# A change to a kernel

A Trainium2 kernel in Tile for eight cores. Each change is traced through the code before it is run; then its result is given, and at the end why.

## The inputs

From the reference program:

~~~python
D_MODEL = 1024
BATCH = 1
SEQ = 512
DEPTH = 1
N_HEADS_A = 8
HEAD_DIM = 64
N_KV_GROUPS = 2
Q_PER_GROUP = N_HEADS_A // N_KV_GROUPS
D_ATTN = N_HEADS_A * HEAD_DIM
D_KV = N_KV_GROUPS * HEAD_DIM
CMP_BLOCK = 32
CMP_STRIDE = 16
CMP_HIDDEN = 256
SLC_BLOCK = 64
N_SELECT = 16
N_LOCAL = 2
WINDOW = 512
Q_CHUNK = 128
ATTN_SCALE = HEAD_DIM ** -0.5
NEG = -1e30
FORCE_SCORE = 1e4
D_RNN = D_MODEL
N_RNN_BLOCKS = 16
RNN_BLOCK = D_RNN // N_RNN_BLOCKS
CONV_WIDTH = 4
LRU_C = 8.0
D_FF = 4 * D_MODEL
EPS = 1e-6
IN_SIZES = (D_ATTN, D_KV, D_KV, D_KV, D_KV, D_KV, D_KV, N_HEADS_A * 3, D_RNN, D_RNN, D_MODEL, D_MODEL)
IN_SPLITS = tuple(int(v) for v in np.cumsum(IN_SIZES)[:-1])
D_IN = int(sum(IN_SIZES))
kernel_name = "hybrid_nsa_rglru_gated_block"
~~~

The reference program's inputs, by name, type and shape, before any split over the cores:

~~~text
x: bfloat16 [1, 512, 1024]
norm1_w: bfloat16 [1, 1024]
w_in: bfloat16 [1, 1024, 5400]
cmp_pos_k: bfloat16 [1, 32, 64]
cmp_pos_v: bfloat16 [1, 32, 64]
cmp_k_w1: bfloat16 [1, 2048, 256]
cmp_k_w2: bfloat16 [1, 256, 64]
cmp_v_w1: bfloat16 [1, 2048, 256]
cmp_v_w2: bfloat16 [1, 256, 64]
conv_w: bfloat16 [1, 4, 1024]
conv_b: bfloat16 [1, 1024]
lru_w_a: bfloat16 [1, 16, 64, 64]
lru_b_a: bfloat16 [1, 1024]
lru_w_i: bfloat16 [1, 16, 64, 64]
lru_b_i: bfloat16 [1, 1024]
lru_lambda: bfloat16 [1, 1024]
w_up_attn: bfloat16 [1, 512, 1024]
w_up_rnn: bfloat16 [1, 1024, 1024]
w_out: bfloat16 [1, 1024, 1024]
norm2_w: bfloat16 [1, 1024]
mlp_w1: bfloat16 [1, 1024, 4096]
mlp_w2: bfloat16 [1, 4096, 1024]
final_norm_w: bfloat16 [1024]
~~~

## The kernel

This version passes the check below.

~~~python
import concourse.bass as bass
import concourse.tile as tile
from concourse import mybir
ALL = ("core_a", "core_b", "hbm")
BF = mybir.dt.bfloat16
F32 = mybir.dt.float32
AF = mybir.ActivationFunctionType
OP = mybir.AluOpType
AX = mybir.AxisListType
NEG = -1e30
EPS = 1e-6
GROUPS = [list(range(8))]
def input_shard_spec():
    return {
        "conv_w": (None, None, ALL),
        "conv_b": (None, ALL),
        "lru_w_a": (None, ALL, None, None),
        "lru_b_a": (None, ALL),
        "lru_w_i": (None, ALL, None, None),
        "lru_b_i": (None, ALL),
        "lru_lambda": (None, ALL),
        "cmp_k_w1": (None, None, ("core_b", "hbm")),
        "cmp_v_w1": (None, None, ("core_b", "hbm")),
        "w_up_attn": (None, None, ALL),
        "w_up_rnn": (None, None, ALL),
        "mlp_w1": (None, None, ALL),
        "mlp_w2": (None, ALL, None),
    }
def kernel(tc, ins, outs):
    nc = tc.nc
    x, out = ins["x"][0], outs[0][0]
    w_in = ins["w_in"][0]
    pid = nc.sync.partition_id()
    grp = pid // 4
    ET = mybir.EngineType
    ordered = {ET.PE, ET.DVE, ET.Activation, ET.Pool, ET.SP}
    with tc.sbuf_pool(name="sb", bufs=1) as sb, tc.psum_pool(name="ps", bufs=1) as psp, tc.manual_schedule(engines=ordered):
        def T(name, shape, dt=BF, tag=None):
            return sb.tile(shape, dt, name=name, tag=tag or name)
        nbuf = {"z": 3, "s": 3, "o": 2}
        def ps(tag, shape=(128, 512), dt=F32):
            return psp.tile(list(shape), dt, name=tag, tag=tag, bufs=nbuf[tag])
        mm = nc.tensor.matmul
        act = nc.scalar.activation
        vts = nc.vector.tensor_scalar
        vtt = nc.vector.tensor_tensor
        stt = nc.vector.scalar_tensor_tensor
        nc.scalar.preload_act_table_set("natural_log_exp_and_others")
        ident = T("ident", [128, 128])
        nc.gpsimd.memset(ident[:], 1.0)
        nc.gpsimd.affine_select(ident[:], ident[:], pattern=[[-1, 128]], compare_op=OP.is_equal, fill=0.0, base=0, channel_multiplier=1)
        powc = T("powc", [128, 1], F32)
        nc.vector.memset(powc[:], -0.5)
        xt = T("xt", [128, 4, 1024], tag="B")
        for i in range(4):
            nc.sync.dma_start(out=xt[:, i, :], in_=x[i * 128:(i + 1) * 128, :])
        vecs = T("vecs", [24, 128])
        for i, t in enumerate((ins["norm1_w"][0], ins["norm2_w"][0], ins["final_norm_w"][:])):
            nc.scalar.dma_start(out=vecs[8 * i:8 * i + 8, :], in_=t.rearrange("(a b) -> a b", b=128))
        vecb = T("vecb", [32, 136])
        nc.gpsimd.dma_start(out=vecb[0:4, 0:128], in_=ins["conv_w"][0])
        for i, k in enumerate(("conv_b", "lru_b_a", "lru_b_i", "lru_lambda")):
            nc.gpsimd.dma_start(out=vecb[4 + i:5 + i, 0:128], in_=ins[k][:, :])
        pos = T("pos", [32, 128])
        nc.gpsimd.dma_start(out=pos[:, 0:64], in_=ins["cmp_pos_k"][0])
        nc.gpsimd.dma_start(out=pos[:, 64:128], in_=ins["cmp_pos_v"][0])
        def wload(dst, col, n):
            nc.sync.dma_start(out=dst, in_=w_in[:, bass.ds(col, n)].rearrange("(j p) c -> p j c", p=128))
        wqk = T("wqk", [128, 8, 2, 64])
        wload(wqk[:, :, 1, :], pid * 128 - grp * 448 + 768, 64)
        wload(wqk[:, :, 0, :], pid * 64, 64)
        wxr = T("wxr", [128, 8, 128])
        wload(wxr[:], pid * 128 + 1304, 128)
        wc = T("wc", [128, 8, 2, 64])
        wload(wc[:, :, 0, :], grp * 64 + 512, 64)
        wload(wc[:, :, 1, :], grp * 64 + 640, 64)
        wgr = T("wgr", [128, 8, 128])
        wload(wgr[:], pid * 128 + 2328, 128)
        cw1 = T("cw1", [128, 32, 64])
        wg3 = T("wg3", [128, 8, 3])
        wga = T("wga", [128, 8, 128])
        wgb = T("wgb", [128, 8, 128])
        xo = T("xo", [64, 1024])
        wua = T("wua", [128, 8, 128])
        wua_src = ins["w_up_attn"][0].rearrange("(h d) c -> d h c", d=64)
        wur = T("wur", [128, 8, 128])
        wo = T("wo", [128, 8, 1024])
        w1 = T("w1", [128, 8, 512])
        w2 = T("w2", [128, 4, 1024])
        def gate(dst, src):
            nc.vector.tensor_copy(dst, src)
        cw2k = T("cw2k", [128, 4, 128])
        cw2v = T("cw2v", [128, 4, 64])
        wa = T("wa", [128, 128])
        wi = T("wi", [128, 128])
        nc.vector.memset(wa[:], 0.0)
        nc.vector.memset(wi[:], 0.0)
        nc.vector.memset(cw2k[:], 0.0)
        nc.vector.memset(cw2v[:], 0.0)
        for t, k in ((wa, "lru_w_a"), (wi, "lru_w_i")):
            nc.gpsimd.dma_start(out=t[0:64, 0:64], in_=ins[k][0, 0])
            nc.gpsimd.dma_start(out=t[64:128, 64:128], in_=ins[k][0, 1])
        nc.gpsimd.dma_start(out=cw2k[0:64, :, 0:64], in_=ins["cmp_k_w2"][0].rearrange("(j p) c -> p j c", p=64))
        nc.gpsimd.dma_start(out=cw2v[64:128, :, :], in_=ins["cmp_v_w2"][0].rearrange("(j p) c -> p j c", p=64))
        onesd = T("onesd", [128, 128])
        nc.vector.memset(onesd[:], 1.0 / 1024.0)
        g4 = (nc.vector.partition_id() // 4) * 4
        xr = T("xr", [128, 515])
        nc.vector.memset(xr[:, 0:3], 0.0)
        hg = T("hg", [128, 32])
        nc.vector.memset(hg[:], 0.0)
        kcT = T("kcT", [128, 128])
        nc.vector.memset(kcT[:, 32:128], 0.0)
        vecp = ps("s", [128, 24], BF)
        nc.tensor.transpose(vecp[:], vecs[:], ident[0:24, 0:24])
        vec = T("vec", [128, 24], F32)
        nc.vector.tensor_copy(vec[:], vecp[:])
        n1w, n2w, fw = vec[:, 0:8], vec[:, 8:16], vec[:, 16:24]
        junk = T("junk", [128, 1024], tag="gel")
        ssq = T("ssq", [128, 4], F32)
        rstd = T("rstd", [128, 4], F32)
        xnT = T("xnT", [128, 8, 512])
        for h in range(2):
            for i in (2 * h, 2 * h + 1):
                act(junk[:], xt[:, i, :], AF.Square, accum_out=ssq[:, i:i + 1])
            for j2 in range(4):
                tp = ps("z" if j2 % 2 else "s", [128, 2, 256], BF)
                for e in range(2):
                    for i in range(2):
                        j = 2 * j2 + e
                        nc.tensor.transpose(tp[:, e, i * 128:(i + 1) * 128], xt[:, 2 * h + i, j * 128:(j + 1) * 128], ident[:])
                for e in range(2):
                    j = 2 * j2 + e
                    d = xnT[:, j, 256 * h:256 * h + 256]
                    if e == 1 and h == 1 and j2 == 3:
                        act(d, tp[:, e, :], AF.Copy, scale=n1w[:, j:j + 1])
                    else:
                        nc.vector.tensor_scalar_mul(d, tp[:, e, :], n1w[:, j:j + 1])
        msq = T("msq", [128, 4], F32)
        vts(msq[:], ssq[:], 1.0 / 1024.0, EPS, op0=OP.mult, op1=OP.add)
        nc.gpsimd.tensor_tensor(rstd[:], msq[:], powc[:, 0:1].to_broadcast([128, 4]), op=OP.pow)
        rhi, rlo = T("rhi", [128, 4]), T("rlo", [128, 4])
        nc.vector.tensor_copy(rhi[:], rstd[:])
        vtt(rlo[:], rstd[:], rhi[:], op=OP.subtract)
        rb = T("rb", [128, 512], F32)
        def row_broadcast():
            rbp = ps("s")
            for i in range(4):
                for n, r in enumerate((rhi, rlo)):
                    mm(rbp[:, 128 * i:128 * i + 128], lhsT=r[:, i:i + 1].to_broadcast([128, 128]), rhs=ident[:], start=(n == 0), stop=(n == 1))
            nc.scalar.copy(rb[:], rbp[:])
        def proj(lhs, tag="z"):
            p = ps(tag)
            for j in range(8):
                mm(p[:], lhsT=lhs(j), rhs=xnT[:, j, :], start=(j == 0), stop=(j == 7))
            return p
        def exchange(dst, src, **pattern):
            with tc.collective(replica_groups=GROUPS, shared_outs=[dst], sems=1) as cc:
                (recv,) = cc.sems
                inc = cc.remote_dma_broadcast_einops(dst, src, remote_sem=recv, **pattern)
                cc.wait_inc(recv, inc, acquire=[dst])
        GATHER = dict(repeat="R p f -> S p R f")
        SCATTER = dict(rearrange="R p S f -> S p R f")
        def gelu_x2(dst, xin, sq, inner, th):
            act(sq, xin, AF.Square)
            vts(sq, sq, 0.044715, 1.0, op0=OP.mult, op1=OP.add)
            vtt(inner, xin, sq, op=OP.mult)
            r = act(th, inner, AF.Tanh, scale=0.7978845608028654)
            stt(dst, in0=th, scalar=1.0, in1=xin, op0=OP.add, op1=OP.mult)
            return r
        qkp = ps("z")
        for h in range(2):
            for j in range(8):
                mm(qkp[:, 256 * h:256 * h + 256], lhsT=wqk[:, j, :, :], rhs=xnT[:, j, 256 * h:256 * h + 256], start=(j == 0), stop=(j == 7))
        row_broadcast()
        qT = T("qT", [128, 512])
        vtt(qT[:], qkp[:], rb[:], op=OP.mult)
        kvA = T("kvA", [64, 8, 512], tag="D")
        exchange(kvA[:], qT[64:128, :], **GATHER)
        gate(cw1[:, 0, 0:1], qT[:, 0:1])
        for lo, k in ((0, "cmp_k_w1"), (64, "cmp_v_w1")):
            nc.sync.dma_start(out=cw1[lo:lo + 64, :, :], in_=ins[k][0].rearrange("(a d) h -> d a h", d=64))
        wload(wg3[:], pid * 3 + 1280, 3)
        wload(wga[:], pid * 128 + 3352, 128)
        wload(wgb[:], pid * 128 + 4376, 128)
        vecq = ps("s", [128, 64], BF)
        nc.tensor.transpose(vecq[:, 0:8], vecb[0:8, 0:128], ident[0:8, 0:8])
        nc.tensor.transpose(vecq[:, 32:64], pos[:], ident[0:32, 0:32])
        xrp = proj(lambda j: wxr[:, j, :])
        vecc = T("vecc", [128, 8], F32)
        nc.vector.tensor_copy(vecc[:], vecq[:, 0:8])
        posT = T("posT", [128, 32])
        nc.vector.tensor_copy(posT[:], vecq[:, 32:64])
        cvw, cvb, ba, bi, lam = vecc[:, 0:4], vecc[:, 4:5], vecc[:, 5:6], vecc[:, 6:7], vecc[:, 7:8]
        cvd = T("cvd", [128, 4, 128])
        vtt(cvd[:], ident[:].unsqueeze(1).to_broadcast([128, 4, 128]), cvw.unsqueeze(2).to_broadcast([128, 4, 128]), op=OP.mult)
        sp8 = T("sp8", [128, 6], F32)
        nc.vector.tensor_scalar_mul(sp8[:, 0:1], lam, -1.0)
        vtt(sp8[:, 1:2], lam, sp8[:, 0:1], op=OP.min)
        act(sp8[:, 2:3], sp8[:, 1:2], AF.Exp)
        act(sp8[:, 3:4], sp8[:, 2:3], AF.Ln, bias=1.0)
        nc.scalar.preload_act_table_set("exp_and_others")
        vtt(xr[:, 3:515], xrp[:], rb[:], op=OP.mult)
        stt(sp8[:, 4:5], in0=sp8[:, 0:1], scalar=0.0, in1=sp8[:, 3:4], op0=OP.max, op1=OP.add)
        nc.vector.tensor_scalar_mul(sp8[:, 5:6], sp8[:, 4:5], -4.0)
        nc.vector.tensor_scalar_mul(sp8[:, 4:5], sp8[:, 4:5], 4.0)
        cpos, cneg = sp8[:, 4:5], sp8[:, 5:6]
        hb = T("hb", [128, 2], F32)
        nc.vector.tensor_scalar_mul(hb[:, 0:1], ba, 0.5)
        nc.vector.tensor_scalar_mul(hb[:, 1:2], bi, 0.5)
        cp = proj(lambda j: wc[:, j, :, :])
        xcp = ps("z")
        for i in range(4):
            mm(xcp[:], lhsT=cvd[:, i, :], rhs=xr[:, i:i + 512], start=(i == 0), stop=(i == 3))
        kcvc = T("kcvc", [128, 512])
        vtt(kcvc[:], cp[:], rb[:], op=OP.mult)
        xcb = T("xcb", [128, 512])
        act(xcb[:], xcp[:], AF.Identity, bias=cvb)
        kb = T("kb", [128, 31, 32])
        for hf in range(2):
            vtt(kb[:, :, hf * 16:hf * 16 + 16],
                kcvc[:, hf * 16:hf * 16 + 496].rearrange("p (n s) -> p n s", s=16),
                posT[:, hf * 16:hf * 16 + 16].unsqueeze(1).to_broadcast([128, 31, 16]), op=OP.add)
        mk = T("mk", [128, 128])
        nc.gpsimd.memset(mk[:], 0.0)
        nc.gpsimd.affine_select(mk[:], mk[:], pattern=[[-1, 128]], compare_op=OP.is_ge, fill=NEG, base=0, channel_multiplier=1)
        mt = T("mt", [128, 128])
        nc.gpsimd.memset(mt[:], 0.0)
        nc.gpsimd.affine_select(mt[:], mt[:], pattern=[[1, 128]], compare_op=OP.is_ge, fill=NEG, base=0, channel_multiplier=-1)
        kT = [T("ks", [128, 512]), T("kw", [128, 512])]
        vaug = T("vaug", [128, 4, 2, 65])
        hgl = T("hgl", [128, 4, 128])
        vcaug = T("vcaug", [128, 65])
        nc.gpsimd.memset(kT[0][64:128, :], 0.0)
        nc.gpsimd.memset(kT[1][64:128, :], 0.0)
        nc.gpsimd.memset(vaug[:, :, :, 64:65], 1.0)
        nc.gpsimd.memset(hgl[:], 0.0)
        nc.gpsimd.memset(vcaug[:, 64:65], 1.0)
        mtc = T("mtc", [128, 512])
        nc.gpsimd.memset(mtc[:], 0.0)
        nc.gpsimd.affine_select(mtc[:], mtc[:], pattern=[[1, 512]], compare_op=OP.is_ge, fill=NEG, base=-31, channel_multiplier=-16)
        mkc = T("mkc", [128, 4, 31])
        nc.gpsimd.memset(mkc[:], 0.0)
        nc.gpsimd.affine_select(mkc[:], mkc[:], pattern=[[128, 4], [-16, 31]], compare_op=OP.is_ge, fill=NEG, base=-31, channel_multiplier=1)
        grp_ = proj(lambda j: wgr[:, j, :])
        rp, ip = ps("z"), ps("z")
        mm(rp[:], lhsT=wa[:], rhs=xcb[:], start=True, stop=True)
        mm(ip[:], lhsT=wi[:], rhs=xcb[:], start=True, stop=True)
        tr, ti_ = T("tr", [128, 512], F32), T("ti", [128, 512], F32)
        u, av, bv = T("u", [128, 512], F32), T("av", [128, 512], F32), T("bv", [128, 512], F32)
        act(tr[:], rp[:], AF.Tanh, scale=0.5, bias=hb[:, 0:1])
        act(av[:], tr[:], AF.Exp, scale=cneg, bias=cneg)
        act(u[:], tr[:], AF.Tanh, scale=cpos, bias=cpos)
        act(ti_[:], ip[:], AF.Tanh, scale=0.5, bias=hb[:, 1:2])
        gr, g1, g2, g3 = (T(n, [128, 512], F32, tag=n) for n in ("gr", "g1", "g2", "g3"))
        gel = T("gel", [128, 512], F32)
        vtt(gr[:], grp_[:], rb[:], op=OP.mult)
        for a in range(2):
            nc.vector.tensor_copy(kT[a][0:64, :], kvA[:, bass.ds(g4 + 2 * a, 1), :].squeeze(1))
        vd = T("vd", [128, 512])
        for a in range(2):
            nc.vector.tensor_copy(vd[64 * a:64 * a + 64, :], kvA[:, bass.ds(g4 + 2 * a + 1, 1), :].squeeze(1))
        for lo in (0, 64):
            nc.sync.dma_start(out=wua[lo:lo + 64, :, :], in_=wua_src)
        nc.sync.dma_start(out=wur[:], in_=ins["w_up_rnn"][0].rearrange("(j p) c -> p j c", p=128))
        for c in range(2):
            nc.sync.dma_start(out=xo[32 * c:32 * c + 32, :], in_=x[bass.ds(pid * 32 + 256 * c, 32), :])
        negm = T("negm", [128, 3, 4])
        scm = T("scm", [128, 4, 31], F32)
        acc = T("acc", [128, 4, 64], F32)
        att = T("att", [128, 4, 64])
        attT = [T("attT0", [128, 128]), T("attT1", [128, 128])]
        den = T("den", [128, 2, 3, 2], F32)
        def row_max(a, qi):
            nk = 128 * (qi + 1)
            sp = ps("s")
            mm(sp[:, 0:nk], lhsT=qT[:, qi * 128:(qi + 1) * 128], rhs=kT[a][:, 0:nk], start=True, stop=False)
            mm(sp[:, nk - 128:nk], lhsT=ident[:], rhs=mk[:], start=False, stop=True)
            nc.vector.tensor_reduce(negm[:, a, qi:qi + 1], sp[:, 0:nk], axis=AX.X, op=OP.max, negate=True)
        def minus_max(dst, a, q0, q1, stop):
            for qi in range(q0 // 128, q1 // 128):
                o = qi * 128 - q0
                mm(dst[:, o:o + 128], lhsT=negm[:, a, qi:qi + 1].to_broadcast([128, 128]), rhs=ident[:], start=False, stop=stop and o + q0 + 128 == q1)
        hk, hv = ps("o", [128, 31]), ps("o", [128, 31])
        for a in range(32):
            for t, lo in ((hk, 0), (hv, 64)):
                mm(t[lo:lo + 64, :], lhsT=cw1[lo:lo + 64, a, :], rhs=kb[lo:lo + 64, :, a], start=(a == 0), stop=(a == 31), tile_position=(lo, lo))
        hx = T("hx", [128, 31], F32)
        nc.vector.tensor_copy(hx[0:64, :], hk[0:64, :])
        nc.vector.tensor_copy(hx[64:128, :], hv[64:128, :])
        hsq, hin, hth = (T(n, [128, 31], F32) for n in ("hsq", "hin", "hth"))
        gelu_x2(hg[:, 0:31], hx[:], hsq[:], hin[:], hth[:])
        hgA = T("hgA", [128, 8, 32])
        exchange(hgA[:], hg[:], **GATHER)
        vtp = ps("s", [128, 4, 128], BF)
        for i in range(4):
            nc.tensor.transpose(vtp[:, i, :], vd[:, 128 * i:128 * i + 128], ident[:])
        act(bv[:], av[:], AF.Square)
        nc.scalar.copy(vaug[:, :, :, 0:64], vtp[:].rearrange("p i (a d) -> p i a d", a=2))
        act(g1[:], gr[:], AF.Square)
        nc.scalar.preload_act_table_set("sqrt_and_others")
        for a in range(2):
            row_max(a, 0)
        stt(u[:], in0=bv[:], scalar=1.0, in1=u[:], op0=OP.add, op1=OP.mult)
        act(bv[:], u[:], AF.Sqrt, scale=0.25)
        nc.scalar.preload_act_table_set("exp_and_others")
        stt(ti_[:], in0=ti_[:], scalar=1.0, in1=xcb[:], op0=OP.add, op1=OP.mult)
        for a in range(2):
            row_max(a, 1)
        vts(g1[:], g1[:], 0.044715, 1.0, op0=OP.mult, op1=OP.add)
        vtt(g2[:], gr[:], g1[:], op=OP.mult)
        act(g3[:], g2[:], AF.Tanh, scale=0.7978845608028654)
        vtt(bv[:], bv[:], ti_[:], op=OP.mult)
        hs = T("hs", [128, 512], F32)
        rnT = [T("rnT0", [128, 256]), T("rnT1", [128, 256])]
        attA = [T(f"attA{c}", [128, 8, 128]) for c in range(2)]
        rnA = [T(f"rnA{c}", [128, 8, 256]) for c in range(2)]
        for c in range(2):
            sl = slice(256 * c, 256 * c + 256)
            nc.vector.tensor_tensor_scan(hs[:, sl], av[:, sl], bv[:, sl], 0.0 if c == 0 else hs[:, 255:256], op0=OP.mult, op1=OP.add)
            stt(gel[:, sl], in0=g3[:, sl], scalar=1.0, in1=gr[:, sl], op0=OP.add, op1=OP.mult)
            stt(rnT[c][:], in0=hs[:, sl], scalar=0.5, in1=gel[:, sl], op0=OP.mult, op1=OP.mult)
        exchange(rnA[0][:], rnT[0][:], **GATHER)
        exchange(rnA[1][:], rnT[1][:], **GATHER)
        gas, gbs = T("gas", [128, 512], F32), T("gbs", [128, 512], F32)
        gp = ps("s", [128, 4, 4])
        for i in range(4):
            for j in range(8):
                mm(gp[:, i, 0:3], lhsT=xnT[:, j, i * 128:(i + 1) * 128], rhs=wg3[:, j, :], start=(j == 0), stop=(j == 7))
        gt = T("gt", [128, 4, 3], F32)
        gates = T("gates", [128, 4, 3], F32)
        vtt(gt[:], gp[:, :, 0:3], rstd[:].unsqueeze(2).to_broadcast([128, 4, 3]), op=OP.mult)
        act(gt[:], gt[:], AF.Tanh, scale=0.5)
        vts(gates[:], gt[:], 0.5, 0.5, op0=OP.mult, op1=OP.add)
        gap = proj(lambda j: wga[:, j, :])
        nc.vector.tensor_copy(hgl[:, :, 0:32], hgA[:, bass.ds(g4, 4), :])
        gate(wo[:, 0, 0:1], hgl[:, 0, 0:1])
        for q in range(4):
            nc.sync.dma_start(out=wo[:, 2 * q:2 * q + 2, :], in_=ins["w_out"][0, 256 * q:256 * q + 256, :].rearrange("(j p) c -> p j c", p=128))
        kcp = ps("o", [128, 32])
        for i in range(4):
            mm(kcp[:], lhsT=cw2k[:, i, :], rhs=hgl[:, i, 0:32], start=(i == 0), stop=(i == 3))
        nc.vector.tensor_scalar_mul(kcT[:, 0:32], kcp[:], 0.5)
        vcp = ps("o", [128, 64])
        for i in range(4):
            mm(vcp[:], lhsT=hgl[:, i, :], rhs=cw2v[:, i, :], start=(i == 0), stop=(i == 3))
        nc.vector.tensor_scalar_mul(vcaug[:, 0:64], vcp[:], 0.5)
        def row_max_cmp():
            scp = ps("s", [128, 4, 32])
            for qi in range(4):
                mm(scp[:, qi, 0:31], lhsT=qT[:, qi * 128:(qi + 1) * 128], rhs=kcT[:, 0:31], start=True, stop=True)
            vtt(scm[:], scp[:, :, 0:31], mkc[:], op=OP.add)
            nc.vector.tensor_reduce(negm[:, 2, :], scm[:], axis=AX.X, op=OP.max, negate=True)
            nc.vector.tensor_scalar_min(negm[:, 2, :], negm[:, 2, :], 1e29)
        pT = {}
        def scores(c):
            q0, q1 = 256 * c, 256 * c + 256
            for a in range(2):
                for k0 in range(0, 2 * c + 2, 2):
                    st = ps("s")
                    p = T(f"pT{a}{c}{k0}", [128, 512])
                    off = 0
                    for kbi in (k0, k0 + 1):
                        lo = max(q0, kbi * 128)
                        n = q1 - lo
                        dg = kbi * 128 >= q0
                        mm(st[:, off:off + n], lhsT=kT[a][:, kbi * 128:kbi * 128 + 128], rhs=qT[:, lo:q1], start=True, stop=False)
                        if dg:
                            mm(st[:, off:off + 128], lhsT=ident[:], rhs=mt[:], start=False, stop=False)
                        minus_max(st[:, off:off + n], a, lo, q1, True)
                        pT[a, c, kbi] = (p, off, lo)
                        off += n
                    act(p[:, 0:off], st[:, 0:off], AF.Exp, scale=0.125)
        def scores_cmp(c):
            q0, q1 = 256 * c, 256 * c + 256
            stc = ps("s", [128, 256])
            mm(stc[:], lhsT=kcT[:], rhs=qT[:, q0:q1], start=True, stop=False)
            mm(stc[:], lhsT=ident[:], rhs=mtc[:, q0:q1], start=False, stop=False)
            minus_max(stc, 2, q0, q1, True)
            pTc = T(f"pTc{c}", [128, 256])
            act(pTc[:], stc[:], AF.Exp, scale=0.125)
            return pTc
        def values(c, o):
            for a in range(2):
                for i in range(2):
                    qi = 2 * c + i
                    for kbi in range(qi + 1):
                        p, off, lo = pT[a, c, kbi]
                        b = off + qi * 128 - lo
                        mm(o[:, a, i, :], lhsT=p[:, b:b + 128], rhs=vaug[:, kbi, a, :], start=(kbi == 0), stop=(kbi == qi))
        def values_cmp(c, o, pTc):
            for i in range(2):
                mm(o[:, 2, i, :], lhsT=pTc[:, i * 128:(i + 1) * 128], rhs=vcaug[:], start=True, stop=True)
        def combine(c, o):
            nc.vector.tensor_scalar_max(den[:, c], o[:, :, :, 64], 1e-20)
            nc.vector.reciprocal(den[:, c], den[:, c])
            for a, g in ((0, 1), (1, 2), (2, 0)):
                vtt(den[:, c, a, :], den[:, c, a, :], gates[:, 2 * c:2 * c + 2, g], op=OP.mult)
            for i in range(2):
                act(acc[:, 2 * c + i, :], o[:, 0, i, 0:64], AF.Copy, scale=den[:, c, 0, i:i + 1])
            for i in range(2):
                qi = 2 * c + i
                stt(acc[:, qi, :], in0=o[:, 1, i, 0:64], scalar=den[:, c, 1, i:i + 1], in1=acc[:, qi, :], op0=OP.mult, op1=OP.add)
            for i in range(2):
                qi = 2 * c + i
                stt(att[:, qi, :], in0=o[:, 2, i, 0:64], scalar=den[:, c, 2, i:i + 1], in1=acc[:, qi, :], op0=OP.mult, op1=OP.add)
        def transposed(c):
            atp = ps("s", [128, 128], BF)
            nc.tensor.transpose(atp[:], att[:, 2 * c:2 * c + 2, :], ident[:])
            nc.vector.tensor_copy(attT[c][:], atp[:])
            exchange(attA[c][:], attT[c][:], **GATHER)
        o0, o1 = ps("o", [128, 3, 2, 65]), ps("o", [128, 3, 2, 65])
        scores(0)
        row_max_cmp()
        values(0, o0)
        pTc = scores_cmp(0)
        for a in range(2):
            row_max(a, 2)
        values_cmp(0, o0, pTc)
        combine(0, o0)
        vtt(gas[:], gap[:], rb[:], op=OP.mult)
        act(gas[:], gas[:], AF.Tanh, scale=0.5)
        for a in range(2):
            row_max(a, 3)
        transposed(0)
        gbp = proj(lambda j: wgb[:, j, :])
        scores(1)
        pTc = scores_cmp(1)
        values(1, o1)
        values_cmp(1, o1, pTc)
        combine(1, o1)
        transposed(1)
        vtt(gbs[:], gbp[:], rb[:], op=OP.mult)
        act(gbs[:], gbs[:], AF.Tanh, scale=0.5)
        gate(w1[:, 0, 0:1], attA[0][:, 0, 0:1])
        for q in range(2):
            nc.sync.dma_start(out=w1[:, 4 * q:4 * q + 4, :], in_=ins["mlp_w1"][0, 512 * q:512 * q + 512, :].rearrange("(j p) c -> p j c", p=128))
        for q in range(2):
            nc.sync.dma_start(out=w2[:, 2 * q:2 * q + 2, :], in_=ins["mlp_w2"][0, 256 * q:256 * q + 256, :].rearrange("(j p) c -> p j c", p=128))
        xop = ps("s", [128, 8, 64], BF)
        for j in range(8):
            nc.tensor.transpose(xop[:, j, :], xo[:, j * 128:(j + 1) * 128], ident[0:64, 0:64])
        xoT = T("xoT", [128, 8, 64], F32)
        nc.scalar.copy(xoT[:], xop[:])
        m1, m2 = T("m1", [128, 512], F32, tag="g1"), T("m2", [128, 512], F32, tag="g2")
        mg, mgA = [T(f"mg{c}", [128, 8, 32]) for c in range(2)], [T(f"mgA{c}", [128, 8, 32]) for c in range(2)]
        x2b, x2 = [T(f"x2b{c}", [128, 256]) for c in range(2)], [T(f"x2{c}", [128, 8, 32], F32) for c in range(2)]
        x2A = [T(f"x2A{c}", [128, 8, 256]) for c in range(2)]
        r2 = T("r2", [128, 2, 32], F32)
        def up(c):
            t0 = 256 * c
            upr = ps("z", [128, 256])
            for j in range(8):
                mm(upr[:], lhsT=wur[:, j, :], rhs=rnA[c][:, j, :], start=(j == 0), stop=(j == 7))
            ups = [ps("z", [128, 128]), ps("z", [128, 128])]
            for h in range(8):
                for b in range(2):
                    mm(ups[b][:], lhsT=wua[64 * b:64 * b + 64, h, :], rhs=attA[c][64 * b:64 * b + 64, h, :], start=(h == 0), stop=(h == 7))
            stt(m2[:, t0:t0 + 256], in0=gbs[:, t0:t0 + 256], scalar=1.0, in1=upr[:], op0=OP.add, op1=OP.mult)
            for b in range(2):
                s = slice(t0 + 128 * b, t0 + 128 * b + 128)
                stt(m1[:, s], in0=gas[:, s], scalar=1.0, in1=ups[b][:], op0=OP.add, op1=OP.mult)
            vtt(mg[c][:].rearrange("p s t -> p (s t)"), m1[:, t0:t0 + 256], m2[:, t0:t0 + 256], op=OP.add)
            exchange(mgA[c][:], mg[c][:], **SCATTER)
        def resid(c):
            x2p = ps("o", [128, 8, 32])
            for d in range(8):
                for j in range(8):
                    mm(x2p[:, d, :], lhsT=wo[:, j, d * 128:(d + 1) * 128], rhs=mgA[c][:, j, :], start=(j == 0), stop=(j == 7))
            stt(x2b[c][:].rearrange("p (d t) -> p d t", t=32), in0=x2p[:], scalar=0.5, in1=xoT[:, :, 32 * c:32 * c + 32], op0=OP.mult, op1=OP.add)
            exchange(x2A[c][:], x2b[c][:], **GATHER)
            stt(x2[c][:], in0=x2p[:], scalar=0.5, in1=xoT[:, :, 32 * c:32 * c + 32], op0=OP.mult, op1=OP.add)
            sq2 = T(f"sq2{c}", [128, 8, 32])
            act(sq2[:], x2[c][:], AF.Square)
            msp = ps("o", [128, 32])
            for d in range(8):
                mm(msp[:], lhsT=onesd[:], rhs=sq2[:, d, :], start=(d == 0), stop=(d == 7))
            nc.vector.tensor_scalar_add(r2[:, c, :], msp[:], EPS)
            nc.vector.reciprocal(r2[:, c, :], r2[:, c, :])
        yA = [T(f"yA{c}", [128, 8, 256]) for c in range(2)]
        def mlp(c, between):
            x2v = x2A[c][:].rearrange("p r (d t) -> p d r t", t=32)
            h2 = []
            for i2 in range(2):
                hp = ps("z", [128, 2, 256])
                for i in range(2):
                    for j in range(8):
                        mm(hp[:, i, :], lhsT=w1[:, j, (2 * i2 + i) * 128:(2 * i2 + i + 1) * 128], rhs=x2v[:, j], start=(j == 0), stop=(j == 7))
                rl = T(f"rl{i2}{c}", [128, 512], F32, tag=("tr", "u")[i2])
                nc.vector.tensor_scalar_max(rl[:], hp[:].rearrange("p a b -> p (a b)"), 0.0)
                h2.append(T(f"h2{i2}{c}", [128, 2, 256]))
                act(h2[i2][:].rearrange("p a b -> p (a b)"), rl[:], AF.Square)
            between()
            yin = T(f"yin{c}", [128, 8, 256], tag="D" if c else "B")
            for d2 in range(4):
                yp = ps("s", [128, 2, 256])
                for e in range(2):
                    d = 2 * d2 + e
                    for i in range(4):
                        mm(yp[:, e, :], lhsT=w2[:, i, d * 128:(d + 1) * 128], rhs=h2[i // 2][:, i % 2, :], start=(i == 0), stop=(i == 3))
                src = yp[:].rearrange("p e (s t) -> p s e t", t=32)
                dst = yin[:].rearrange("p s (d t) -> p s d t", t=32)[:, :, 2 * d2:2 * d2 + 2, :]
                if d2 % 2 == 0:
                    nc.vector.tensor_copy(dst, src)
                else:
                    nc.scalar.copy(dst, src)
            exchange(yA[c][:], yin[:], **SCATTER)
        oA = T("oA", [128, 2, 8, 256], tag="xnT")
        def final(c):
            ysp = ps("o", [128, 8, 32])
            for r in range(8):
                mm(ysp[:].rearrange("p d t -> p (d t)"), lhsT=ident[:], rhs=yA[c][:, r, :], start=(r == 0), stop=(r == 7))
            x3, y3 = T(f"x3{c}", [128, 8, 32]), T(f"y3{c}", [128, 8, 32], F32)
            vtt(y3[:], ysp[:], r2[:, c, :].unsqueeze(1).to_broadcast([128, 8, 32]), op=OP.mult)
            vtt(x3[:], y3[:], x2[c][:], op=OP.add)
            sq3 = T(f"sq3{c}", [128, 8, 4, 32], tag=("ti", "av")[c])
            act(sq3[:], x3[:].unsqueeze(2).to_broadcast([128, 8, 4, 32]), AF.Square)
            opp = ps("o", [128, 2, 128])
            for d in range(8):
                j = d // 2
                mm(opp[32 * j:32 * j + 32, d % 2, :], lhsT=x3[:, d, :], rhs=dfw[:, d, :], start=True, stop=True, tile_position=(0, 32 * j))
            stp = ps("s", [128, 1])
            for d in range(8):
                mm(stp[:], lhsT=sq3[:, d, :, :], rhs=onesd[:, 0:1], start=(d == 0), stop=(d == 7))
            s3 = T(f"s3{c}", [128, 2], F32)
            nc.vector.tensor_scalar_add(s3[:, 0:1], stp[:], EPS)
            nc.gpsimd.tensor_tensor(s3[:, 1:2], s3[:, 0:1], powc[:, 0:1], op=OP.pow)
            ob = T(f"ob{c}", [128, 256])
            nc.vector.tensor_scalar_mul(ob[:], opp[:].rearrange("p a b -> p (a b)"), s3[:, 1:2])
            exchange(oA[:, c], ob[:], **GATHER)
            dst = out[256 * c:256 * c + 256, :].rearrange("(r t) (j f) -> j t r f", t=32, f=256)
            for j in range(4):
                nc.sync.dma_start(out=dst[j], in_=oA[32 * j:32 * j + 32, c])
        dfw = T("dfw", [128, 8, 128], tag="gel")
        for d in range(8):
            nc.gpsimd.tensor_scalar_mul(dfw[:, d, :], ident[:], fw[:, d:d + 1])
        up(0)
        up(1)
        for j in range(8):
            nc.vector.tensor_scalar_mul(w1[:, j, :], w1[:, j, :], n2w[:, j:j + 1])
        resid(0)
        resid(1)
        mlp(0, lambda: None)
        mlp(1, lambda: final(0))
        final(1)
~~~

## The check

Each version is built for the chip and then run in the instruction-level simulator with its race detector on. The run must end, and the outputs must be finite and agree with the reference within bounds. A version can fail by a data race, a semaphore race, a deadlock, NaN or inf, wrong values, a read of memory that it has not written, or a refusal by the build. The simulator fills memory that was never written with NaN and refuses most reads of bytes that still belong to an earlier tile. Tile gives a tile its slot at its first write; tiles of one tag take their slots in the order in which the code first writes them, while other ready work may be reordered; a deadlock over slots is found when the kernel is built.

## Change 1, to the kernel above

~~~diff
--- before.py
+++ after.py
@@ -54,8 +54,10 @@
         xt = T("xt", [128, 4, 1024], tag="B")
         for i in range(4):
             nc.sync.dma_start(out=xt[:, i, :], in_=x[i * 128:(i + 1) * 128, :])
-        vecs = T("vecs", [24, 128])
-        for i, t in enumerate((ins["norm1_w"][0], ins["norm2_w"][0], ins["final_norm_w"][:])):
+        vecn = T("vecn", [8, 128])
+        nc.scalar.dma_start(out=vecn[:], in_=ins["norm1_w"][0].rearrange("(a b) -> a b", b=128))
+        vecs = T("vecs", [16, 128])
+        for i, t in enumerate((ins["norm2_w"][0], ins["final_norm_w"][:])):
             nc.scalar.dma_start(out=vecs[8 * i:8 * i + 8, :], in_=t.rearrange("(a b) -> a b", b=128))
         vecb = T("vecb", [32, 136])
         nc.gpsimd.dma_start(out=vecb[0:4, 0:128], in_=ins["conv_w"][0])
@@ -76,8 +78,9 @@
         wload(wc[:, :, 1, :], grp * 64 + 640, 64)
         wgr = T("wgr", [128, 8, 128])
         wload(wgr[:], pid * 128 + 2328, 128)
+        wg3 = T("wg3", [128, 8, 3])
+        wload(wg3[:], pid * 3 + 1280, 3)
         cw1 = T("cw1", [128, 32, 64])
-        wg3 = T("wg3", [128, 8, 3])
         wga = T("wga", [128, 8, 128])
         wgb = T("wgb", [128, 8, 128])
         xo = T("xo", [64, 1024])
@@ -111,14 +114,16 @@
         nc.vector.memset(hg[:], 0.0)
         kcT = T("kcT", [128, 128])
         nc.vector.memset(kcT[:, 32:128], 0.0)
-        vecp = ps("s", [128, 24], BF)
-        nc.tensor.transpose(vecp[:], vecs[:], ident[0:24, 0:24])
+        vecp = ps("o", [128, 24], BF)
+        nc.tensor.transpose(vecp[:, 0:8], vecn[:], ident[0:8, 0:8])
         vec = T("vec", [128, 24], F32)
-        nc.vector.tensor_copy(vec[:], vecp[:])
+        nc.vector.tensor_copy(vec[:, 0:8], vecp[:, 0:8])
         n1w, n2w, fw = vec[:, 0:8], vec[:, 8:16], vec[:, 16:24]
         junk = T("junk", [128, 1024], tag="gel")
         ssq = T("ssq", [128, 4], F32)
+        msq = T("msq", [128, 4], F32)
         rstd = T("rstd", [128, 4], F32)
+        rhi, rlo = T("rhi", [128, 4]), T("rlo", [128, 4])
         xnT = T("xnT", [128, 8, 512])
         for h in range(2):
             for i in (2 * h, 2 * h + 1):
@@ -132,14 +137,13 @@
                 for e in range(2):
                     j = 2 * j2 + e
                     d = xnT[:, j, 256 * h:256 * h + 256]
-                    if e == 1 and h == 1 and j2 == 3:
+                    if e == 1 and h == 1 and j2 >= 2:
                         act(d, tp[:, e, :], AF.Copy, scale=n1w[:, j:j + 1])
                     else:
                         nc.vector.tensor_scalar_mul(d, tp[:, e, :], n1w[:, j:j + 1])
-        msq = T("msq", [128, 4], F32)
-        vts(msq[:], ssq[:], 1.0 / 1024.0, EPS, op0=OP.mult, op1=OP.add)
-        nc.gpsimd.tensor_tensor(rstd[:], msq[:], powc[:, 0:1].to_broadcast([128, 4]), op=OP.pow)
-        rhi, rlo = T("rhi", [128, 4]), T("rlo", [128, 4])
+                if h == 1 and j2 == 1:
+                    vts(msq[:], ssq[:], 1.0 / 1024.0, EPS, op0=OP.mult, op1=OP.add)
+                    nc.gpsimd.tensor_tensor(rstd[:], msq[:], powc[:, 0:1].to_broadcast([128, 4]), op=OP.pow)
         nc.vector.tensor_copy(rhi[:], rstd[:])
         vtt(rlo[:], rstd[:], rhi[:], op=OP.subtract)
         rb = T("rb", [128, 512], F32)
@@ -172,7 +176,27 @@
         for h in range(2):
             for j in range(8):
                 mm(qkp[:, 256 * h:256 * h + 256], lhsT=wqk[:, j, :, :], rhs=xnT[:, j, 256 * h:256 * h + 256], start=(j == 0), stop=(j == 7))
+            if h == 0:
+                vecq = ps("s", [128, 80], BF)
+                nc.tensor.transpose(vecq[:, 0:8], vecb[0:8, 0:128], ident[0:8, 0:8])
+                nc.tensor.transpose(vecq[:, 32:64], pos[:], ident[0:32, 0:32])
+                nc.tensor.transpose(vecq[:, 64:80], vecs[:], ident[0:16, 0:16])
         row_broadcast()
+        vecc = T("vecc", [128, 8], F32)
+        nc.vector.tensor_copy(vecc[:], vecq[:, 0:8])
+        posT = T("posT", [128, 32])
+        nc.vector.tensor_copy(posT[:], vecq[:, 32:64])
+        nc.vector.tensor_copy(vec[:, 8:24], vecq[:, 64:80])
+        cvw, cvb, ba, bi, lam = vecc[:, 0:4], vecc[:, 4:5], vecc[:, 5:6], vecc[:, 6:7], vecc[:, 7:8]
+        sp8 = T("sp8", [128, 6], F32)
+        nc.vector.tensor_scalar_mul(sp8[:, 0:1], lam, -1.0)
+        vtt(sp8[:, 1:2], lam, sp8[:, 0:1], op=OP.min)
+        act(sp8[:, 2:3], sp8[:, 1:2], AF.Exp)
+        act(sp8[:, 3:4], sp8[:, 2:3], AF.Ln, bias=1.0)
+        nc.scalar.preload_act_table_set("exp_and_others")
+        cvd = T("cvd", [128, 4, 128])
+        for i in range(4):
+            nc.gpsimd.tensor_scalar_mul(cvd[:, i, :], ident[:], cvw[:, i:i + 1])
         qT = T("qT", [128, 512])
         vtt(qT[:], qkp[:], rb[:], op=OP.mult)
         kvA = T("kvA", [64, 8, 512], tag="D")
@@ -180,27 +204,9 @@
         gate(cw1[:, 0, 0:1], qT[:, 0:1])
         for lo, k in ((0, "cmp_k_w1"), (64, "cmp_v_w1")):
             nc.sync.dma_start(out=cw1[lo:lo + 64, :, :], in_=ins[k][0].rearrange("(a d) h -> d a h", d=64))
-        wload(wg3[:], pid * 3 + 1280, 3)
         wload(wga[:], pid * 128 + 3352, 128)
         wload(wgb[:], pid * 128 + 4376, 128)
-        vecq = ps("s", [128, 64], BF)
-        nc.tensor.transpose(vecq[:, 0:8], vecb[0:8, 0:128], ident[0:8, 0:8])
-        nc.tensor.transpose(vecq[:, 32:64], pos[:], ident[0:32, 0:32])
         xrp = proj(lambda j: wxr[:, j, :])
-        vecc = T("vecc", [128, 8], F32)
-        nc.vector.tensor_copy(vecc[:], vecq[:, 0:8])
-        posT = T("posT", [128, 32])
-        nc.vector.tensor_copy(posT[:], vecq[:, 32:64])
-        cvw, cvb, ba, bi, lam = vecc[:, 0:4], vecc[:, 4:5], vecc[:, 5:6], vecc[:, 6:7], vecc[:, 7:8]
-        cvd = T("cvd", [128, 4, 128])
-        vtt(cvd[:], ident[:].unsqueeze(1).to_broadcast([128, 4, 128]), cvw.unsqueeze(2).to_broadcast([128, 4, 128]), op=OP.mult)
-        sp8 = T("sp8", [128, 6], F32)
-        nc.vector.tensor_scalar_mul(sp8[:, 0:1], lam, -1.0)
-        vtt(sp8[:, 1:2], lam, sp8[:, 0:1], op=OP.min)
-        act(sp8[:, 2:3], sp8[:, 1:2], AF.Exp)
-        act(sp8[:, 3:4], sp8[:, 2:3], AF.Ln, bias=1.0)
-        nc.scalar.preload_act_table_set("exp_and_others")
-        vtt(xr[:, 3:515], xrp[:], rb[:], op=OP.mult)
         stt(sp8[:, 4:5], in0=sp8[:, 0:1], scalar=0.0, in1=sp8[:, 3:4], op0=OP.max, op1=OP.add)
         nc.vector.tensor_scalar_mul(sp8[:, 5:6], sp8[:, 4:5], -4.0)
         nc.vector.tensor_scalar_mul(sp8[:, 4:5], sp8[:, 4:5], 4.0)
@@ -208,6 +214,7 @@
         hb = T("hb", [128, 2], F32)
         nc.vector.tensor_scalar_mul(hb[:, 0:1], ba, 0.5)
         nc.vector.tensor_scalar_mul(hb[:, 1:2], bi, 0.5)
+        vtt(xr[:, 3:515], xrp[:], rb[:], op=OP.mult)
         cp = proj(lambda j: wc[:, j, :, :])
         xcp = ps("z")
         for i in range(4):
@@ -216,23 +223,18 @@
         vtt(kcvc[:], cp[:], rb[:], op=OP.mult)
         xcb = T("xcb", [128, 512])
         act(xcb[:], xcp[:], AF.Identity, bias=cvb)
-        kb = T("kb", [128, 31, 32])
-        for hf in range(2):
-            vtt(kb[:, :, hf * 16:hf * 16 + 16],
-                kcvc[:, hf * 16:hf * 16 + 496].rearrange("p (n s) -> p n s", s=16),
-                posT[:, hf * 16:hf * 16 + 16].unsqueeze(1).to_broadcast([128, 31, 16]), op=OP.add)
+        kT = [T("ks", [128, 512]), T("kw", [128, 512])]
+        vaug = T("vaug", [128, 4, 2, 65])
+        hgl = T("hgl", [128, 4, 128])
+        vcaug = T("vcaug", [128, 65])
+        nc.gpsimd.memset(kT[0][64:128, :], 0.0)
+        nc.gpsimd.memset(kT[1][64:128, :], 0.0)
         mk = T("mk", [128, 128])
         nc.gpsimd.memset(mk[:], 0.0)
         nc.gpsimd.affine_select(mk[:], mk[:], pattern=[[-1, 128]], compare_op=OP.is_ge, fill=NEG, base=0, channel_multiplier=1)
         mt = T("mt", [128, 128])
         nc.gpsimd.memset(mt[:], 0.0)
         nc.gpsimd.affine_select(mt[:], mt[:], pattern=[[1, 128]], compare_op=OP.is_ge, fill=NEG, base=0, channel_multiplier=-1)
-        kT = [T("ks", [128, 512]), T("kw", [128, 512])]
-        vaug = T("vaug", [128, 4, 2, 65])
-        hgl = T("hgl", [128, 4, 128])
-        vcaug = T("vcaug", [128, 65])
-        nc.gpsimd.memset(kT[0][64:128, :], 0.0)
-        nc.gpsimd.memset(kT[1][64:128, :], 0.0)
         nc.gpsimd.memset(vaug[:, :, :, 64:65], 1.0)
         nc.gpsimd.memset(hgl[:], 0.0)
         nc.gpsimd.memset(vcaug[:, 64:65], 1.0)
@@ -248,23 +250,27 @@
         mm(ip[:], lhsT=wi[:], rhs=xcb[:], start=True, stop=True)
         tr, ti_ = T("tr", [128, 512], F32), T("ti", [128, 512], F32)
         u, av, bv = T("u", [128, 512], F32), T("av", [128, 512], F32), T("bv", [128, 512], F32)
+        gr, g1, g2, g3 = (T(n, [128, 512], F32, tag=n) for n in ("gr", "g1", "g2", "g3"))
+        gel = T("gel", [128, 512], F32)
+        kb = T("kb", [128, 31, 32])
+        vd = T("vd", [128, 512])
+        def load_kb(hf):
+            vtt(kb[:, :, hf * 16:hf * 16 + 16],
+                kcvc[:, hf * 16:hf * 16 + 496].rearrange("p (n s) -> p n s", s=16),
+                posT[:, hf * 16:hf * 16 + 16].unsqueeze(1).to_broadcast([128, 31, 16]), op=OP.add)
+        for a in range(2):
+            nc.vector.tensor_copy(kT[a][0:64, :], kvA[:, bass.ds(g4 + 2 * a, 1), :].squeeze(1))
+        load_kb(0)
+        load_kb(1)
+        for a in range(2):
+            nc.vector.tensor_copy(vd[64 * a:64 * a + 64, :], kvA[:, bass.ds(g4 + 2 * a + 1, 1), :].squeeze(1))
+        vtt(gr[:], grp_[:], rb[:], op=OP.mult)
         act(tr[:], rp[:], AF.Tanh, scale=0.5, bias=hb[:, 0:1])
         act(av[:], tr[:], AF.Exp, scale=cneg, bias=cneg)
         act(u[:], tr[:], AF.Tanh, scale=cpos, bias=cpos)
+        act(g1[:], gr[:], AF.Square)
+        act(bv[:], av[:], AF.Square)
         act(ti_[:], ip[:], AF.Tanh, scale=0.5, bias=hb[:, 1:2])
-        gr, g1, g2, g3 = (T(n, [128, 512], F32, tag=n) for n in ("gr", "g1", "g2", "g3"))
-        gel = T("gel", [128, 512], F32)
-        vtt(gr[:], grp_[:], rb[:], op=OP.mult)
-        for a in range(2):
-            nc.vector.tensor_copy(kT[a][0:64, :], kvA[:, bass.ds(g4 + 2 * a, 1), :].squeeze(1))
-        vd = T("vd", [128, 512])
-        for a in range(2):
-            nc.vector.tensor_copy(vd[64 * a:64 * a + 64, :], kvA[:, bass.ds(g4 + 2 * a + 1, 1), :].squeeze(1))
-        for lo in (0, 64):
-            nc.sync.dma_start(out=wua[lo:lo + 64, :, :], in_=wua_src)
-        nc.sync.dma_start(out=wur[:], in_=ins["w_up_rnn"][0].rearrange("(j p) c -> p j c", p=128))
-        for c in range(2):
-            nc.sync.dma_start(out=xo[32 * c:32 * c + 32, :], in_=x[bass.ds(pid * 32 + 256 * c, 32), :])
         negm = T("negm", [128, 3, 4])
         scm = T("scm", [128, 4, 31], F32)
         acc = T("acc", [128, 4, 64], F32)
@@ -281,10 +287,24 @@
             for qi in range(q0 // 128, q1 // 128):
                 o = qi * 128 - q0
                 mm(dst[:, o:o + 128], lhsT=negm[:, a, qi:qi + 1].to_broadcast([128, 128]), rhs=ident[:], start=False, stop=stop and o + q0 + 128 == q1)
+        row_max(0, 0)
+        row_max(1, 0)
+        row_max(0, 1)
+        row_max(1, 1)
+        vts(g1[:], g1[:], 0.044715, 1.0, op0=OP.mult, op1=OP.add)
+        vtt(g2[:], gr[:], g1[:], op=OP.mult)
+        act(g3[:], g2[:], AF.Tanh, scale=0.7978845608028654)
         hk, hv = ps("o", [128, 31]), ps("o", [128, 31])
         for a in range(32):
             for t, lo in ((hk, 0), (hv, 64)):
                 mm(t[lo:lo + 64, :], lhsT=cw1[lo:lo + 64, a, :], rhs=kb[lo:lo + 64, :, a], start=(a == 0), stop=(a == 31), tile_position=(lo, lo))
+        vtp = ps("z", [128, 4, 128], BF)
+        for i in range(4):
+            nc.tensor.transpose(vtp[:, i, :], vd[:, 128 * i:128 * i + 128], ident[:])
+        gp = ps("s", [128, 4, 4])
+        for i in range(4):
+            for j in range(8):
+                mm(gp[:, i, 0:3], lhsT=xnT[:, j, i * 128:(i + 1) * 128], rhs=wg3[:, j, :], start=(j == 0), stop=(j == 7))
         hx = T("hx", [128, 31], F32)
         nc.vector.tensor_copy(hx[0:64, :], hk[0:64, :])
         nc.vector.tensor_copy(hx[64:128, :], hv[64:128, :])
@@ -292,24 +312,30 @@
         gelu_x2(hg[:, 0:31], hx[:], hsq[:], hin[:], hth[:])
         hgA = T("hgA", [128, 8, 32])
         exchange(hgA[:], hg[:], **GATHER)
-        vtp = ps("s", [128, 4, 128], BF)
-        for i in range(4):
-            nc.tensor.transpose(vtp[:, i, :], vd[:, 128 * i:128 * i + 128], ident[:])
-        act(bv[:], av[:], AF.Square)
+        gate(wua[:, 0, 0:1], hg[:, 0:1])
+        for lo in (0, 64):
+            nc.sync.dma_start(out=wua[lo:lo + 64, :, :], in_=wua_src)
+        nc.sync.dma_start(out=wur[:], in_=ins["w_up_rnn"][0].rearrange("(j p) c -> p j c", p=128))
+        for c in range(2):
+            nc.sync.dma_start(out=xo[32 * c:32 * c + 32, :], in_=x[bass.ds(pid * 32 + 256 * c, 32), :])
+        def load_wo(q):
+            nc.sync.dma_start(out=wo[:, 2 * q:2 * q + 2, :], in_=ins["w_out"][0, 256 * q:256 * q + 256, :].rearrange("(j p) c -> p j c", p=128))
+        load_wo(0)
+        gt = T("gt", [128, 4, 3], F32)
+        gates = T("gates", [128, 4, 3], F32)
+        vtt(gt[:], gp[:, :, 0:3], rstd[:].unsqueeze(2).to_broadcast([128, 4, 3]), op=OP.mult)
+        act(gt[:], gt[:], AF.Tanh, scale=0.5)
+        nc.scalar.preload_act_table_set("natural_log_exp_and_others")
+        vts(gates[:], gt[:], 0.5, 0.5, op0=OP.mult, op1=OP.add)
+        stt(u[:], in0=bv[:], scalar=1.0, in1=u[:], op0=OP.add, op1=OP.mult)
+        act(bv[:], u[:], AF.Ln, scale=0.25)
+        act(bv[:], bv[:], AF.Exp, scale=0.5)
         nc.scalar.copy(vaug[:, :, :, 0:64], vtp[:].rearrange("p i (a d) -> p i a d", a=2))
-        act(g1[:], gr[:], AF.Square)
-        nc.scalar.preload_act_table_set("sqrt_and_others")
-        for a in range(2):
-            row_max(a, 0)
-        stt(u[:], in0=bv[:], scalar=1.0, in1=u[:], op0=OP.add, op1=OP.mult)
-        act(bv[:], u[:], AF.Sqrt, scale=0.25)
-        nc.scalar.preload_act_table_set("exp_and_others")
         stt(ti_[:], in0=ti_[:], scalar=1.0, in1=xcb[:], op0=OP.add, op1=OP.mult)
-        for a in range(2):
-            row_max(a, 1)
-        vts(g1[:], g1[:], 0.044715, 1.0, op0=OP.mult, op1=OP.add)
-        vtt(g2[:], gr[:], g1[:], op=OP.mult)
-        act(g3[:], g2[:], AF.Tanh, scale=0.7978845608028654)
+        stt(gel[:], in0=g3[:], scalar=1.0, in1=gr[:], op0=OP.add, op1=OP.mult)
+        gas, gbs = T("gas", [128, 512], F32), T("gbs", [128, 512], F32)
+        gap = proj(lambda j: wga[:, j, :])
+        gbp = proj(lambda j: wgb[:, j, :])
         vtt(bv[:], bv[:], ti_[:], op=OP.mult)
         hs = T("hs", [128, 512], F32)
         rnT = [T("rnT0", [128, 256]), T("rnT1", [128, 256])]
@@ -318,33 +344,18 @@
         for c in range(2):
             sl = slice(256 * c, 256 * c + 256)
             nc.vector.tensor_tensor_scan(hs[:, sl], av[:, sl], bv[:, sl], 0.0 if c == 0 else hs[:, 255:256], op0=OP.mult, op1=OP.add)
-            stt(gel[:, sl], in0=g3[:, sl], scalar=1.0, in1=gr[:, sl], op0=OP.add, op1=OP.mult)
             stt(rnT[c][:], in0=hs[:, sl], scalar=0.5, in1=gel[:, sl], op0=OP.mult, op1=OP.mult)
-        exchange(rnA[0][:], rnT[0][:], **GATHER)
-        exchange(rnA[1][:], rnT[1][:], **GATHER)
-        gas, gbs = T("gas", [128, 512], F32), T("gbs", [128, 512], F32)
-        gp = ps("s", [128, 4, 4])
-        for i in range(4):
-            for j in range(8):
-                mm(gp[:, i, 0:3], lhsT=xnT[:, j, i * 128:(i + 1) * 128], rhs=wg3[:, j, :], start=(j == 0), stop=(j == 7))
-        gt = T("gt", [128, 4, 3], F32)
-        gates = T("gates", [128, 4, 3], F32)
-        vtt(gt[:], gp[:, :, 0:3], rstd[:].unsqueeze(2).to_broadcast([128, 4, 3]), op=OP.mult)
-        act(gt[:], gt[:], AF.Tanh, scale=0.5)
-        vts(gates[:], gt[:], 0.5, 0.5, op0=OP.mult, op1=OP.add)
-        gap = proj(lambda j: wga[:, j, :])
+            exchange(rnA[c][:], rnT[c][:], **GATHER)
         nc.vector.tensor_copy(hgl[:, :, 0:32], hgA[:, bass.ds(g4, 4), :])
-        gate(wo[:, 0, 0:1], hgl[:, 0, 0:1])
-        for q in range(4):
-            nc.sync.dma_start(out=wo[:, 2 * q:2 * q + 2, :], in_=ins["w_out"][0, 256 * q:256 * q + 256, :].rearrange("(j p) c -> p j c", p=128))
         kcp = ps("o", [128, 32])
-        for i in range(4):
-            mm(kcp[:], lhsT=cw2k[:, i, :], rhs=hgl[:, i, 0:32], start=(i == 0), stop=(i == 3))
-        nc.vector.tensor_scalar_mul(kcT[:, 0:32], kcp[:], 0.5)
         vcp = ps("o", [128, 64])
-        for i in range(4):
-            mm(vcp[:], lhsT=hgl[:, i, :], rhs=cw2v[:, i, :], start=(i == 0), stop=(i == 3))
-        nc.vector.tensor_scalar_mul(vcaug[:, 0:64], vcp[:], 0.5)
+        def compressed():
+            for i in range(4):
+                mm(kcp[:], lhsT=cw2k[:, i, :], rhs=hgl[:, i, 0:32], start=(i == 0), stop=(i == 3))
+            nc.vector.tensor_scalar_mul(kcT[:, 0:32], kcp[:], 0.5)
+            for i in range(4):
+                mm(vcp[:], lhsT=hgl[:, i, :], rhs=cw2v[:, i, :], start=(i == 0), stop=(i == 3))
+            nc.vector.tensor_scalar_mul(vcaug[:, 0:64], vcp[:], 0.5)
         def row_max_cmp():
             scp = ps("s", [128, 4, 32])
             for qi in range(4):
@@ -409,34 +420,38 @@
             nc.tensor.transpose(atp[:], att[:, 2 * c:2 * c + 2, :], ident[:])
             nc.vector.tensor_copy(attT[c][:], atp[:])
             exchange(attA[c][:], attT[c][:], **GATHER)
-        o0, o1 = ps("o", [128, 3, 2, 65]), ps("o", [128, 3, 2, 65])
         scores(0)
+        compressed()
         row_max_cmp()
+        for a in range(2):
+            row_max(a, 2)
+        o0 = ps("o", [128, 3, 2, 65])
         values(0, o0)
         pTc = scores_cmp(0)
         for a in range(2):
-            row_max(a, 2)
+            row_max(a, 3)
         values_cmp(0, o0, pTc)
+        pTc = scores_cmp(1)
         combine(0, o0)
-        vtt(gas[:], gap[:], rb[:], op=OP.mult)
-        act(gas[:], gas[:], AF.Tanh, scale=0.5)
-        for a in range(2):
-            row_max(a, 3)
+        scores(1)
         transposed(0)
-        gbp = proj(lambda j: wgb[:, j, :])
-        scores(1)
-        pTc = scores_cmp(1)
+        o1 = ps("o", [128, 3, 2, 65])
         values(1, o1)
         values_cmp(1, o1, pTc)
         combine(1, o1)
         transposed(1)
-        vtt(gbs[:], gbp[:], rb[:], op=OP.mult)
-        act(gbs[:], gbs[:], AF.Tanh, scale=0.5)
-        gate(w1[:, 0, 0:1], attA[0][:, 0, 0:1])
+        gate(wo[:, 2, 0:1], attT[0][:, 0:1])
+        for q in range(1, 4):
+            load_wo(q)
+        gate(w1[:, 0, 0:1], attA[1][:, 0, 0:1])
         for q in range(2):
             nc.sync.dma_start(out=w1[:, 4 * q:4 * q + 4, :], in_=ins["mlp_w1"][0, 512 * q:512 * q + 512, :].rearrange("(j p) c -> p j c", p=128))
         for q in range(2):
             nc.sync.dma_start(out=w2[:, 2 * q:2 * q + 2, :], in_=ins["mlp_w2"][0, 256 * q:256 * q + 256, :].rearrange("(j p) c -> p j c", p=128))
+        vtt(gas[:], gap[:], rb[:], op=OP.mult)
+        act(gas[:], gas[:], AF.Tanh, scale=0.5)
+        vtt(gbs[:], gbp[:], rb[:], op=OP.mult)
+        act(gbs[:], gbs[:], AF.Tanh, scale=0.5)
         xop = ps("s", [128, 8, 64], BF)
         for j in range(8):
             nc.tensor.transpose(xop[:, j, :], xo[:, j * 128:(j + 1) * 128], ident[0:64, 0:64])
~~~

### Trace

1. Hunks in order.
 - `vecs` splits into `vecn` [8,128] and `vecs` [16,128].
 - The `wg3` load moves up on SP.
 - `vecp` moves from tag "s" to "o" and only columns 0:8 are used.
 - `msq`, `rstd`, `rhi` and `rlo` move; the rstd work is issued at h=1, j2=1; two e=1 evacuations go to or stay on ScalarE.
 - `vecq` grows to 80 columns and is written between the halves of `qkp`; its copies, `sp8` and `cvd` follow `row_broadcast()`, with `cvd` now on GpSimd.
 - `xr`, `kb`, `vd`, `gr`, the kT copies and the memsets are reordered.
 - Four `row_max` calls and the g1/g2/g3 work move up; `vtp` goes to tag "z"; `gp` moves up.
 - The `wua`, `wur` and `xo` loads are gated by `hg`; `load_wo(0)` follows them on SP without a gate of its own.
 - Sqrt becomes Ln then Exp; `gel` is formed whole; `gap` and `gbp` move up; the rnA exchanges move inside the loop.
 - `compressed()` is deferred, the attention order changes, the wo/w1 gates change, and gas/gbs move later.

2. Norm vectors. Does every column of `vec` have a writer before its first reader? `vec[:, 0:8]` comes from `vecp[:, 0:8]`, the transpose of `vecn` ([8,128] to [128,8] with an 8x8 identity). n1w is read only in the xnT loop, after that copy. `vec[:, 8:24]` comes from `vecq[:, 64:80]`, the transpose of the 16 rows of `vecs`: rows 0-7 norm2, 8-15 final norm. So n2w is columns 8:16 and fw is 16:24, as the slices expect. Their readers are the w1 scaling and `dfw`, near the end. Unused vecp columns 8:24 are never read.

3. Statistics. At h=1, j2=1 the squares for i=0..3 have been issued, so all four columns of `ssq` have a writer before `vts(msq...)`. `rhi` and `rlo` are written after the pow. No missing producer here.

4. `vecq` holds three bf16 transposes in columns 0:8, 32:64 and 64:80. The Trainium skill's PSUM page says 2-byte transposes write pairs and overwrite; starts and counts are even, so each lands at its own address. The transposes clear bits only in vecq's bank, not qkp's. The gap 8:32 is not read.

5. `cvd` on GpSimd: `nc.gpsimd.tensor_scalar_mul(cvd[:, i, :], ident[:], cvw[:, i:i + 1])`. ident and vecc are both in SBUF and cvw is an fp32 [128,1] column, so the engine's PSUM ban is not met. Four trips fill cvd[:, 0..3, :], and the xcp matmuls read it later.

6. All five engines are in `ordered`, so a slot deadlock needs a first write placed ahead of the last accessor of the tile three back (two for "o"). Tag "z" by hand: four tp tiles, then qkp 5, xrp 6, cp 7, xcp 8, grp_ 9, rp 10, ip 11, vtp 12, gap 13, gbp 14, upr 15, ups 16 and 17.
 - xcp waits for qkp, read by the qT product earlier.
 - grp_ waits for xrp, read by `vtt(xr[:, 3:515]...)`, placed before cp.
 - rp waits for cp (kcvc), and ip for xcp (xcb).
 - vtp waits for grp_, read by `vtt(gr...)` before the row maxima.
 - gap waits for rp (act tr) and gbp for ip (act ti_), both earlier.
 - upr waits for vtp, read by the vaug copy.
 - ups wait for gap and gbp, which stay live through attention. Does anything take "z" meanwhile? No: scores, row_max and atp use "s". The gas and gbs products come before `up(0)`.

7. Tag "s": four tp, vecq 5, rbp 6, row_max 7-10, gp 11, st 12 and 13, scp 14. Tile 8 waits for vecq, copied earlier; 9 waits for rbp, copied by ScalarE; scp waits for gp, read by `vtt(gt...)` before scores(0). Afterwards each tile is consumed right after its matmuls. No cycle.

8. Tag "o": vecp, hk, hv, kcp, vcp, o0, o1, x2p. The slot is given at first write, so kcp and vcp take theirs inside `compressed()`. hv needs vecp's copy; kcp and vcp need the hx copies; o0 needs kcp's read, which `compressed()` issues before `values(0, o0)`; o1 needs vcp's read. combine(0) and combine(1) precede the resid tiles. This closes too. Bank count remains 3+3+2=8, and vtp takes 1024 bytes of a bank.

9. Attention order. scores(0) needs negm for qi 0 and 1 of a=0,1: the four early row maxima write them, after kT's copies, the kT memsets and mk. row_max_cmp follows compressed(), so kcT[:, 0:32] is written. row_max(a,2) and row_max(a,3) precede scores(1). Is pTc overwritten too early? `values_cmp(0, o0, pTc)` is issued before `pTc = scores_cmp(1)`, and the tiles have distinct names. values(0) reads vaug, whose columns 0:64 and 64 both have earlier writers. `gates` is written before combine(0).

10. o0 accumulation: values and values_cmp use disjoint columns, and each start/stop group finishes before the next start. A start clears bits, not data, on the skill's PSUM page, so a finished group keeps its sums. gp has the same sequential form.

11. Gates. `gate(wua[:, 0, 0:1], hg[:, 0:1])` is overwritten by both halves of the wua load. load_wo(0) writes rows 0:2 of wo; the gate at wo[:, 2, 0:1] is inside q=1's area; q=1..3 fill 2:8. The w1 gate reads attA[1] after its exchange was issued; VectorE then waits on peers, whose sends need only earlier work. No circular wait appears.

12. Ln/Exp. u becomes (1+a²)·tanh(c), which equals 1−a²; exp(0.5·ln(0.25u)) is 0.5·sqrt(u), the former value. Could u be zero? c = 4·softplus(−lam)·(1+tr), positive unless tanh saturates at exactly −1; u uses tanh rather than 1−a², so small c keeps u above zero. Input magnitudes are not printed, so this is a residual risk of −inf before Exp. A negative u is not reachable with c at or above zero.

13. Tables. The tanh of g3, hth and gt all precede the new natural-log preload. The later gas and gbs Tanh has no explicit preload, and that set is not named as holding tanh. The skill's ScalarE page says a compiler pass places a load before each activation needing one, so this costs a load and not the result.

14. Tag reuse: "gel" runs junk, gel, dfw; the squares finish before the whole-tile `stt(gel[:]...)`, and the rnT products precede dfw. g1 and g2 are dead before m1 and m2. g3 has its writer before gel. SBUF grows only by vecn's 256 bytes.

15. Weighing: slots, producers, banks and operands all close. The riskiest access is o0's first write over kcp's slot, closed by `nc.vector.tensor_scalar_mul(kcT[:, 0:32], kcp[:], 0.5)` being issued earlier inside `compressed()`. The remaining doubt is Ln of an exact zero. The forecast is a pass.

Verdict before the run: it passes the check (chance of passing: 83 in 100).

### Result

The version produced NaN or inf.

~~~text
concourse.bass_interp.WorkerFailure: Worker process crashed during simulation: 1 (exit code 1), 2 (exit code 1), 3 (exit code 1), 4 (exit code 1), 5 (exit code 1), 6 (exit code 1), 7 (exit code 1), 8 (exit code 1)
Worker 1 raised bass_rust.NonfiniteError: dt.float32@u_389_set:[[512, 128], [1, 512]]_acted has 1023 nonfinite elements, 1.56097412109375%
(The other workers' errors are in this exception's `raised`, and on stderr.)
~~~

## Trying a fix

Step 12 names this risk. The float32 `u` in Worker 1's message is likely the input of `act(bv[:], u[:], AF.Ln, scale=0.25)`; its 1023 nonfinite elements are likely Ln of exact zeros, which Sqrt accepted. A positive floor before Ln is needed; the other Ln takes at least 1.

~~~diff
--- before.py
+++ after.py
@@ -329,4 +329,5 @@
         vts(gates[:], gt[:], 0.5, 0.5, op0=OP.mult, op1=OP.add)
         stt(u[:], in0=bv[:], scalar=1.0, in1=u[:], op0=OP.add, op1=OP.mult)
+        nc.vector.tensor_scalar_max(u[:], u[:], 1e-12)
         act(bv[:], u[:], AF.Ln, scale=0.25)
         act(bv[:], bv[:], AF.Exp, scale=0.5)
~~~

The floor makes every Ln argument at least 2.5e-13, so Ln and the Exp after it stay finite. A former zero becomes a factor of 5e-7, negligible even when summed over 512 positions. No tile is added, and the in-place write is ordered between the product and Ln on the same buffer. What remains is a fault in the reordered attention or exchanges that the stop hid, or another origin of the nonfinite values. Chance of passing: 82 in 100.

The patched version passed the check.

The run confirms that keeping `u` at or above 1e-12 before `Ln` removes the nonfinite result, and that the reordered exchanges and attention pass this check. It does not show which inputs made the zeros; the patched version was not run on a chip. The patch cures the fault and keeps the change, for one more VectorE pass and a raised value wherever `u` is below 1e-12. Flooring the tanh factor before the `stt` would also do.

## Why change 1 failed

The deciding rule comes from the message: a nonfinite activation result stops the simulator, whatever the next instruction would make of it. The passing kernel had `AF.Sqrt` on this argument, and the root of zero is zero. The floor would also lift a negative `u`, but the passing kernel took `Sqrt` of the same argument without a nonfinite result, which leaves zero. The Trainium skill's ScalarE page measures exp of -inf as 0, which would be the right root; the pair was not run on a chip.

The trace in hindsight. Step 12 found the right line and asked "Could u be zero?", then left it as "a residual risk of −inf before Exp". It tested only the small-c end, where "u uses tanh rather than 1−a²", and treated exact saturation as a matter of unprinted magnitudes.

The printed code shows two routes to an exact zero: `act(tr[:], rp[:], AF.Tanh, scale=0.5, ...)` reaches -1 in fp32 at a moderately negative argument, and `AF.Ln, bias=1.0` loses a small exponential beside 1, so `cpos` can vanish for a large positive `lam`. The step's "positive unless tanh saturates" overlooks the second. Which of the two occurred was not run; the patched version floors `u` after both.

The removed `Sqrt`, which takes zero, and the added `Ln`, which does not, were both in the diff, and nothing printed kept `u` away from zero. Step 15 named Ln of an exact zero as the remaining doubt, and still forecast a pass.

To carry over. Where a change replaces `Sqrt` by `Ln` and `Exp`, check whether the argument can round to exactly zero in fp32, through a saturated tanh or a vanishing factor, and whether a printed bias or clamp keeps it positive; the simulator refuses the intermediate -inf even if the later `Exp` would turn it into 0.
